# A change to a kernel

A Trainium2 kernel in raw Bass. Each change is traced through the code before it is run; then its result is given, and at the end why.

## The inputs

From the reference program:

~~~python
D_MODEL = 1024
BATCH = 1
SEQ = 256
DEPTH = 2
GRID_W = 64
CTX_LEN = 256
N_MIXERS = 2
N_HEADS = 16
N_KV_HEADS = 4
HEAD_DIM = D_MODEL // N_HEADS
GROUP = N_HEADS // N_KV_HEADS
Q_DIM = N_HEADS * HEAD_DIM
KV_DIM = N_KV_HEADS * HEAD_DIM
WINDOW = 128
BLOCK = 128
ROPE_THETA = 10000.0
ROPE_QUARTER = HEAD_DIM // 4
CONV_WIDTH = 3
D_FF = 2816
N_MOD = 9
RMS_EPS = 1e-6
NEG_INF = -1e30
HALF_STEP = 0.5
GROUP_WIDTH = 256
MIX_WIDTH = 4 * GROUP_WIDTH
Q_BLOCK = 128
EPS = 1e-6
A_HEADS = 4
A_HEAD_DIM = 64
IDX_HEADS = 8
IDX_DIM = 32
TOPK_MAX = 256
REL_BUCKETS = 32
REL_MAX_DIST = 128
B_HEADS = 4
B_KEY_DIM = 32
B_VAL_DIM = 64
B_GATE_RANK = 16
B_GATE_TAU = 16.0
B_CHUNK = 64
C_CHANNELS = 256
C_KERNEL = 31
D_HEADS = 4
D_Q_RANK = 256
D_KV_RANK = 128
D_NOPE = 64
D_ROPE = 32
D_V = 64
D_QK = D_NOPE + D_ROPE
IN_WIDTH = sum(IN_WIDTHS)
_drawn_inputs = setup_inputs
def setup_inputs(seed=0):
    out = dict(first_inputs(seed))
    for name, value in second_inputs(seed + 1).items():
        if name != "x":
            out[name + "_2"] = value
    return out
def setup_inputs(seed=0):
    import zlib
    import numpy as np
    out = dict(_drawn_inputs(seed))
    spreads = {}
    factors = {'attn_sink': 8.0,
     'a_q_norm_2': 8.0,
     'a_k_norm_2': 8.0,
     'b_gate_bias_2': 3.088,
     'b_out_norm_2': 3.081,
     'd_qa_norm_2': 8.0,
     'd_kva_norm_2': 4.753,
     'd_q_norm_2': 8.0,
     'd_k_norm_2': 8.0,
     'rel_bias_2': 2.851}
    for name, (base, spread) in spreads.items():
        noise = np.random.default_rng([zlib.crc32(name.encode()), seed]).standard_normal(out[name].shape)
        drawn = base * np.exp(spread * noise) if base else spread * noise
        out[name] = __import__('jax').numpy.asarray(drawn.astype(out[name].dtype))
    for name, factor in factors.items():
        out[name] = (out[name] * factor).astype(out[name].dtype)
    return out
~~~

## The kernel

This version passes the check below. Parts that the changes do not touch are left out, as marked.

~~~python
from contextlib import ExitStack
import numpy as np
import concourse.bass as bass
from concourse import mybir
F32 = mybir.dt.float32
F32R = mybir.dt.float32r
U32 = mybir.dt.uint32
ACT = mybir.ActivationFunctionType
ALU = mybir.AluOpType
AXX = mybir.AxisListType.X
P = 128
D = 1024
DC = D // P
T = 256
# ... lines 15 to 22 stand in the diff
def out_bank(d):
    return (d + 4) % 8
C_A, C_G = 0, 2
B_Q, B_K, B_V, B_G, B_R = 4, 5, 6, 8, 9
D_Q, D_KV, D_PE = 11, 13, 14
A_Q, A_K, A_V, I_Q, I_K, I_W = 15, 17, 19, 21, 23, 24
# ... lines 29 to 34 stand in the diff
    def add(kind, **k):
        plan.append((kind, dict(c) | k))
    def pre(N, coef):
# ... lines 38 to 40 left out
    def gu(N):
# ... lines 42 to 45 left out
    def out(N, nk):
        add("out", N=N, nk=nk)
        c["unit"] += nk
    def post(N, coef):
        add("post", N=N, coef=coef)
# ... lines 51 to 66 stand in the diff
                add("attn", N=N)
                c["unit"] += 12
                c["hid"] += DC
# ... lines 70 to 72 left out
    for l in range(2):
        for part in range(3):
# ... lines 75 to 78 left out
            else:
                add("mix", l=l)
                c["unit"] += N_IN + 2
                c["hid"] += DC
                out(T, DC)
            add("add", weight=1.0 if part == 1 else 0.5)
# ... lines 85 to 91 stand in the diff
    for name, n in [("g1", 12 * DC), ("g2", 6 * DC), ("convw", 3 * DC), ("bmod", 2 * NMOD * DC), ("sink", 16)] + [
            (f"{name}{l}", n) for l in range(2) for name, n in
            [("aq", 1), ("ak", 1), ("bg", 1), ("bo", 1), ("cw", 62), ("cb", 2), ("cn", 2), ("dqa", 2), ("dkva", 1),
             ("dq", 1), ("dk", 1)]]:
        VEC[name] = at
# ... lines 97 to 103 stand in the diff
            return ctx.enter_context(nc.sbuf_tensor(name, shape, dt))
        sems = {}
        def S(name):
            if name not in sems:
                sems[name] = es.enter_context(nc.semaphore(name))
            return sems[name]
# ... lines 110 to 118 stand in the diff
        y0 = sb("y0", [P, 2 * T])
        rt = sb("rt", [P, 2 * T])
        rstd = sb("rstd", [P, 2 * T])
# ... lines 122 to 127 stand in the diff
        epsc = sb("epsc", [P, 1])
        zc = sb("zc", [P, 1])
# ... lines 130 to 142 stand in the diff
            rl = sb("rl", [32, 4], F32, c1)
        with ExitStack() as c1:
            sb("conv_pad", [P, DC, 2 * T], F32, c1)
# ... lines 146 to 160 left out
        with ExitStack() as c1:
            Z = sb("Z", [P, N_IN, T], F32, c1)
# ... lines 163 to 166 left out
            cn_hi = sb("cn_hi", [P, 3, T], F32R, c1)
# ... lines 168 to 171 left out
            with ExitStack() as c2:
# ... lines 173 to 180 left out
                ST = sb("ST", [P, 3, 2 * P], F32, c2)
            with ExitStack() as c2:
# ... lines 183 to 188 left out
                LG = dt1
                PR = DV
# ... lines 191 to 199 left out
        CD, SD, scanm = (mtab[:, T * i:T * (i + 1)] for i in range(3))
# ... lines 201 to 236 stand in the diff
        def coef(c, t, v):
            l, part = c
# ... lines 239 to 241 left out
            return vec[:, at:at + 1], zc[:, 0:1]
        S_STEP = [0]
# ... lines 244 to 273 stand in the diff
                    pe.matmul(ps[:, 4, 0:N], ones, sq[:, t % 2, 0:N], start=(t == 0),
                              stop=(t == DC - 1)).then_inc(S("ss_done"), 1)
            def gu_pe(c):
                N, b = c["N"], c["unit"]
                pe.wait_ge(S("h_ready"), c["h"])
                with pe.Fori(0, FC // 2) as i:
# ... lines 280 to 285 stand in the diff
                def one(j, i, k, start, stop):
                    u, s, _ = unit(b + j, i)
                    pe.wait_ge(S("lo_ready"), u + 1)
                    pe.wait_ge(S("ulo_ready"), c["hid"] - nk + k + 3)
# ... lines 290 to 298 stand in the diff
                if nk == FC:
                    with pe.Fori(0, (nk - 4) // 4) as i:
                        for j in range(4):
                            one(2 + j, i, 4 * i + (2 + j), False, False)
                    first = 2 + (nk - 4) // 4 * 4
                else:
                    first = 2
                for k in range(first, nk):
                    one(k, 0, k, False, k == nk - 1)
# ... lines 308 to 320 stand in the diff
                for n in range(12):
# ... lines 322 to 365 left out
            def pair_slot(h):
                return 2 * (h % 2) + h // 2
            def mix_pe(c):
# ... lines 369 to 429 left out
                pe.matmul(ps[:, 6, :], bones64, sqm[:, 0:2, :].rearrange("p a t -> p (a t)"), start=True,
# ... lines 431 to 445 stand in the diff
                for n in range(4):
# ... lines 447 to 503 left out
                for qb in range(TT):
# ... lines 505 to 520 stand in the diff
                elif kind == "out":
# ... lines 522 to 533 left out
        def _(act):
# ... lines 535 to 538 left out
            def pre_act(c):
# ... lines 540 to 549 left out
                for t in range(DC):
                    act.wait_ge(S("tn_ready"), c["h"] + t + 1)
                    if c["h"] + t - 1 > 0:
                        act.wait_ge(S("h_ready"), c["h"] + t - 1)
                    for v, r in halves(N):
                        a, s = coef(c["coef"], t, v)
                        ins = act.activation(gt[:, t % 2, r], ut[:, t % 2, r], ACT.Identity, bias=s, scale=a)
                    ins.then_inc(S("hf_ready"), 1)
            def gu_act(c):
                N, b = c["N"], c["unit"]
                with act.Fori(0, FC // 2) as i:
                    for j in range(2):
                        split_hi(act, b + 2 * j + 2, i)
# ... lines 563 to 568 stand in the diff
                with act.Fori(0, full) as i:
                    for j in range(4):
                        split_hi(act, b + 2 + j, i)
                for k in range(4 * full, nk):
                    split_hi(act, b + 2 + k)
# ... lines 574 to 579 stand in the diff
                        act.wait_ge(S("y0_ready"), c["post_n"] + 1)
# ... lines 581 to 583 left out
                root(c, N, 1.0 / D)
# ... lines 585 to 603 stand in the diff
                act.dma_start(atab[:, :], attabs).then_inc(S("atab_loaded"), 16)
                for n in range(12):
                    split_hi(act, b + n + 2)
                    act.wait_ge(S("unit_done"), b + n + 1)
                    dst = AK[:, n, :] if n < 2 else AV[:, n - 2, :] if n < 4 else AQ[:, n - 4, :]
                    act.activation(dst, ps[:, n % 4, 0:2 * T if n < 4 else T], ACT.Copy).then_inc(S("w_evac"), 1)
                act.wait_ge(S("w_vt"), 1)
                for n in range(2):
                    act.activation(VV[:, :, P * n:P * (n + 1)],
                                   ps[:, 5 + n, :].rearrange("p (t v) -> p t v", t=4), ACT.Copy).then_inc(S("w_vv"), 1)
# ... lines 614 to 633 left out
            def mix_act(c):
# ... lines 635 to 702 left out
                def attend(q0, qb):
                    kc, n = P * (qb + 1), 4 * l + q0 + qb + 1
                    act.wait_ge(S("s_nm"), n)
                    for h in range(4):
                        ins = act.activation(PR[:, h, 0:kc], LG[:, h, 0:kc], ACT.Exp, bias=am[:, 4 + h:5 + h],
# ... lines 708 to 710 left out
                    for t in range(qb + 1):
                        ins = act.activation(PTm[:, t, :, P * qb:P * (qb + 1)],
# ... lines 713 to 731 left out
            act.dma_start(cv[:, :, :], cvec).then_inc(S("small_loaded"), 16)
            act.dma_start(vec[:, :], vecs).then_inc(S("small_loaded"), 16)
            act.dma_start(tabs[:, :], ctabs).then_inc(S("small_loaded"), 16)
# ... lines 735 to 761 stand in the diff
                elif kind == "out":
# ... lines 763 to 772 left out
        def _(dve):
# ... lines 774 to 777 left out
            def pre_dve(c):
                N, h = c["N"], c["h"]
                recip(c, N)
                def lo(t):
# ... lines 782 to 792 left out
            def gu_dve(c):
                N, b, hid = c["N"], c["unit"], c["hid"]
                with dve.Fori(0, FC // 2) as i:
                    for j in range(2):
                        split_lo(dve, b + 2 * j + 2, i)
                        split_lo(dve, b + 2 * j + 3, i)
                        dve.wait_ge(S("silu_done"), FC * c["ffn"] + 2 * i + (j + 1))
                        dve.wait_ge(S("unit_done"), b + 2 * j + 2 + 4 * i)
# ... lines 801 to 806 stand in the diff
                with dve.Fori(0, full) as i:
# ... lines 808 to 811 left out
            def post_dve(c):
                N = c["N"]
                l, part = c["coef"]
# ... lines 815 to 819 left out
                for t in range(DC):
# ... lines 821 to 825 left out
                    for v, r in halves(N):
                        ins = dve.scalar_tensor_tensor(xT[:, t, r], ut[:, t % 2, r], CG[:, l, part, t, v:v + 1],
                                                       xT[:, t, r], ALU.mult, ALU.add)
                    ins.then_inc(S("x_ready"), 1)
            def add_dve(c):
                dve.wait_ge(S("unit_done"), c["unit"])
                for t in range(DC):
                    dve.scalar_tensor_tensor(xT[:, t, 0:T], ps[:, out_bank(t), 0:T], c["weight"], xT[:, t, 0:T],
                                             ALU.mult, ALU.add).then_inc(S("x_ready"), 1)
# ... lines 835 to 848 stand in the diff
                    dve.wait_ge(S("cy_ready"), n + 1)
                    dve.wait_ge(S("cu_ready"), n + 1)
                    for m, o in ((0, 0), (2, 2)):
                        w = VEC["convw"] + DC * m + n
                        dve.scalar_tensor_tensor(cy[:, n % 2, :, :], cu[:, n % 2, :, o:o + T], vec[:, w:w + 1],
                                                 cy[:, n % 2, :, :], ALU.mult, ALU.add).then_inc(S("cy_tap"), 1)
                        dve.wait_ge(S("cy_tap"), 2 * n + (1 if o == 0 else 2))
# ... lines 856 to 861 stand in the diff
                    split_lo(dve, b + n + 2)
                dve.wait_ge(S("w_perm"), 1)
                dve.wait_ge(S("atab_loaded"), 16)
                for n in range(5):
                    dst = AK[:, :, 0:T] if n == 0 else AQ[:, 2 * n - 2:2 * n, :]
                    cs = ropeW[0 if n == 0 else 2].unsqueeze(1).broadcast_to([P, 2, T])
                    sn = ropeW[1 if n == 0 else 3].unsqueeze(1).broadcast_to([P, 2, T])
                    dve.tensor_tensor(rp1[:, n % 2], dst, cs, ALU.mult).then_inc(S("w_rp"), 1)
# ... lines 870 to 899 left out
                    dve.tensor_copy(ut[:, cc % 2, 0:T], ps[:, 4 + cc % 2, 0:T]).then_inc(S("gated"), 1)
# ... lines 901 to 908 left out
            def mix_dve(c):
                b, l, hid = c["unit"], c["l"], c["hid"]
                V = lambda name, i=0: vec[:, VEC[f"{name}{l}"] + i:VEC[f"{name}{l}"] + i + 1]
                def need(name, per, k):
                    dve.wait_ge(S(name), per * l + k)
                step = [S_STEP[0]]
# ... lines 915 to 943 left out
                for n in range(3):
                    r = rm[:, T:2 * T] if n == 2 else rm[:, 0:T]
                    g = V("dkva") if n == 2 else V("dqa", n)
                    ins = dve.scalar_tensor_tensor(cnf[:, n, :], Z[:, D_Q + n, :], g, r, ALU.mult, ALU.mult)
# ... lines 948 to 968 left out
                    dve.tensor_copy(ut[:, ch, 0:T], hc[:, ch, :]).then_inc(S("gated"), 1)
# ... lines 970 to 1023 left out
                    dve.tensor_tensor(ut[:, ch, 0:T], OB[:, ch, :], Z[:, B_R + ch, :], ALU.mult).then_inc(S("gated"), 1)
# ... lines 1025 to 1043 left out
                def attend(q0, qb, scale, bias):
# ... lines 1045 to 1060 left out
                    for h in range(4):
                        ins = dve.tensor_scalar(PR[:, h, 0:kc], PR[:, h, 0:kc], am[:, 12 + h:13 + h], None, ALU.mult)
# ... lines 1063 to 1068 left out
                        dve.tensor_copy(ut[:, ch, 0:T], ps[:, 6, T * ch:T * (ch + 1)]).then_inc(S("gated"), 1)
# ... lines 1070 to 1103 left out
                S_STEP[0] = step[0]
            dve.memset(epsc[:, :], EPS)
# ... lines 1106 to 1135 stand in the diff
                elif kind == "out":
                    out_dve(c)
# ... lines 1138 to 1148 left out
        def _(pool):
            pool.memset(stepper[:, 0:1], 0.0).then_inc(S("ulo_ready"), 1)
            pool.memset(stepper[:, 1:2], 0.0).then_inc(S("ulo_ready"), 1)
            def pre_pool(c):
                N, h = c["N"], c["h"]
                for t in range(DC):
                    pool.wait_ge(S("hf_ready"), h + t + 1)
                    pool.tensor_copy(h_hi[:, t, 0:N], gt[:, t % 2, 0:N]).then_inc(S("h_hi_ready"), 1)
            def split_hidden(c, k, par, N, hi, lo):
                pool.wait_ge(S("gated"), c["hid"] + k + 1)
                pool.tensor_copy(hi[:, k, 0:N], ut[:, par, 0:N]).then_inc(S("uhi_ready"), 1)
                pool.wait_ge(S("uhi_ready"), c["hid"] + k + 1)
                pool.tensor_tensor(lo[:, k, 0:N], ut[:, par, 0:N], hi[:, k, 0:N],
                                   ALU.subtract).then_inc(S("ulo_ready"), 1)
# ... lines 1163 to 1169 stand in the diff
                elif kind == "conv":
# ... lines 1171 to 1181 left out
def in_units(w, heads=None):
    k, n = w.shape
    return w.reshape(k // P, P, n // P, P).transpose(2, 1, 0, 3).reshape(n // P, P, k)
def out_units(w):
    return w.reshape(-1, P, D)
def head_of(chunk, half):
    return (2 * (chunk // 4) + half) * 4 + chunk % 4
def weight_stream(a):
    units = []
    HD = 64
    def ffn(gu, down):
        g, u = in_units(gu[:, :DFF]), in_units(gu[:, DFF:])
# ... lines 1194 to 1205 stand in the diff
            wo = a["attn_w_o"][0].reshape(16, HD, D)[order].reshape(1024, D)
            units.extend([in_units(w[:, 1024:]), in_units(q), out_units(wo)])
        ffn(a["ffn_w_gu"][l, 1], a["ffn_w_down"][l, 1])
    for l in range(2):
        ffn3(a["ffn1_gate_2"][l], a["ffn1_up_2"][l], a["ffn1_down_2"][l])
        w = a["w_in_2"][l]
        z = np.zeros((D, P), w.dtype)
        def put(at, first, width, n=1):
            m = z.copy()
            for j in range(n):
                m[:, at + j * width:at + (j + 1) * width] = w[:, first:first + width]
            return m
        parts = [w[:, 1848:2360], w[:, 1064:1576], put(0, 1576, 16), w[:, 1592:1848], w[:, 2360:2744],
                 put(64, 2744, 32), w[:, 0:1024], put(0, 1024, 32, 4), put(0, 1056, 8)]
        units.append(in_units(np.concatenate(parts, 1)))
        uq = np.zeros((2, P, 4, P), w.dtype)
        uq[..., :96] = a["d_uq_2"][l].reshape(2, P, 4, 96)
        units.append(uq.transpose(1, 0, 2, 3).reshape(1, P, D))
        ukv = np.zeros((P, D), w.dtype)
        ukv[:, :512] = a["d_ukv_2"][l]
        units.append(ukv[None])
        units.append(out_units(a["w_out_2"][l].reshape(4, 256, D)[ORDER].reshape(1024, D)))
        ffn3(a["ffn2_gate_2"][l], a["ffn2_up_2"][l], a["ffn2_down_2"][l])
    return np.concatenate(units, 0)
# ... lines 1230 to 1260 left out
def tables():
# ... lines 1262 to 1270 left out
    ctabs = np.concatenate([one, np.eye(P, dtype=f), b64, o96, rotation(0, 4, 16), rotation(64, 1, 16),
# ... lines 1272 to 1283 left out
    CD, SD = np.where(on, np.cos(ang), 1).astype(f), np.where(on, np.sin(ang), 0).astype(f)
# ... lines 1285 to 1291 left out
    mix = np.concatenate([CD, SD, scan, lev], 1)
# ... lines 1293 to 1295 left out
    onehot = (np.arange(32)[:, None] == buck[None]).astype(f)
    return [np.ascontiguousarray(m.astype(f)) for m in (ctabs, att, mix, onehot)]
def chunked(x):
    return x.T.reshape(DC, P, -1).transpose(1, 0, 2)
# ... lines 1300 to 1309 stand in the diff
def kernel(**inputs):
# ... lines 1311 to 1319 left out
~~~

## The check

Each version is built for the chip and then run in the instruction-level simulator with its race detector on. The run must end, and the outputs must be finite and agree with the reference within bounds. A version can fail by a data race, a semaphore race, a deadlock, NaN or inf, wrong values, a read of memory that it has not written, or a refusal by the build. The simulator fills memory that was never written with NaN and refuses most reads of bytes that still belong to an earlier tile.

## Change 1, to the kernel above

~~~diff
--- before.py
+++ after.py
@@ -15,8 +15,7 @@
 TT = T // P
 DFF = 2816
 FC = DFF // P
-RAW = 4
-SPLIT = 2
+RING = 4
 EPS = 1e-6
 NMOD = 9
 NEG = -1.0e30
@@ -29,6 +28,8 @@
 N_IN = 25
 KTAPS = 31
 LEVELS = 6
+MB = NMOD * D // 512
+MOD_CONV = MB - FC // 2
 def make_plan():
     plan = []
     c = dict(unit=0, norm=0, post=0, post_n=0, ffn=0, hid=0, h=0)
@@ -51,16 +52,24 @@
         c["norm"] += 1
         c["post"] += 1
         c["post_n"] += 1
+    add("mod")
+    c["unit"] += 4 * MB
     for l in range(2):
         for part in range(3):
             N = T if (l, part) == (1, 2) else 2 * T
             pre(2 * T if (l, part) == (1, 1) else N, (l, part))
-            if part != 1:
+            if (l, part) == (0, 0):
+                add("gu_mod", N=N)
+                c["unit"] += 4 * FC
+                c["ffn"] += 1
+                c["hid"] += FC
+                out(N, FC)
+            elif part != 1:
                 gu(N)
                 out(N, FC)
             elif l == 0:
                 add("conv", N=N)
-                c["unit"] += 3 * DC
+                c["unit"] += 3 * DC + 4 * MOD_CONV
                 c["hid"] += DC
                 out(N, DC)
             else:
@@ -85,7 +94,6 @@
             c["post"] += 1
     return plan, c["unit"], c["post"]
 PLAN, UNITS, NPOST = make_plan()
-DO = ("mod",)
 VEC = {}
 def vec_columns():
     at = 0
@@ -97,7 +105,7 @@
         at += n
     return at
 NVEC = vec_columns()
-def build(nc, xin, wst, wmod, cvec, vecs, ctabs, attabs, mixtabs, bup, relb, onehot, out):
+def build(nc, xin, wst, cvec, vecs, ctabs, attabs, mixtabs, bup, relb, onehot, out):
     es = ExitStack()
     with es:
         def sb(name, shape, dt=F32, ctx=es):
@@ -110,9 +118,7 @@
         xT = sb("xT", [P, DC, 2 * T])
         h_hi = sb("h_hi", [P, DC, 2 * T], F32R)
         h_lo = sb("h_lo", [P, DC, 2 * T], F32R)
-        raw = sb("raw", [P, RAW, D])
-        w_hi = sb("w_hi", [P, SPLIT, D], F32R)
-        w_lo = sb("w_lo", [P, SPLIT, D], F32R)
+        w_hi = sb("w_hi", [P, RING, D], F32R)
         gt = sb("gt", [P, 2, 2 * T])
         ut = sb("ut", [P, 2, 2 * T])
         sq = sb("sq", [P, 2, 2 * T])
@@ -122,6 +128,7 @@
         tabs = sb("tabs", [P, 6 * P + 3 * T])
         vec = sb("vec", [P, vecs.shape[1]])
         cv = sb("cv", [P, DC, 2])
+        cs = sb("cs", [P, DC, 4], F32R)
         MOD = sb("MOD", [P, 2, NMOD * DC, 2])
         CA = sb("CA", [P, 2, 3, DC, 2])
         CG = sb("CG", [P, 2, 3, DC, 2])
@@ -130,13 +137,15 @@
         stepper = sb("stepper", [P, 2])
         ones, ident, bones64, ones96, permW, permD = (tabs[:, P * i:P * (i + 1)] for i in range(6))
         caus1, caus0, bmask = (tabs[:, 6 * P + T * i:6 * P + T * (i + 1)] for i in range(3))
+        with ExitStack() as c1:
+            raw = sb("raw", [P, RING, D], F32, c1)
+        w_lo = sb("w_lo", [P, RING, D], F32R)
         biasA = sb("biasA", [P, 4, T])
         bupt = sb("bupt", [16, 2, P])
         with ExitStack() as c1:
             u_hi = sb("u_hi", [P, FC, 2 * T], F32R, c1)
             u_lo = sb("u_lo", [P, FC, 2 * T], F32R, c1)
         with ExitStack() as c1:
-            mraw = sb("mraw", [P, RAW, D], F32, c1)
             sqb = sb("sqb", [P, 4, 384], F32, c1)
             rbb = sb("rbb", [32, 4, P], F32, c1)
             oh = sb("oh", [32, 384], F32, c1)
@@ -201,36 +210,81 @@
         levm = mtab[:, 3 * T:(3 + LEVELS + 1) * T].rearrange("p (l k) -> p l k", l=LEVELS + 1)
         bandW = atab[:, 0:4 * T].rearrange("p (b k) -> p b k", b=2)
         skew = nc.dram_tensor("skew", (P, 4, 384), F32).ap()
+        mod_rows = nc.dram_tensor("mod_rows", (2, 4, NMOD * D), F32).ap()
         skewed = bass.AP(skew.tensor, 127, [[4 * 384 - 1, P], [384, 4], [1, T]])
         ropeW = [atab[:, 4 * T + T * i:4 * T + T * (i + 1)] for i in range(4)]
         ps = es.enter_context(nc.psum_tensor("ps", [P, 8, 512], F32))
-        def unit(b, i):
-            return b + 4 * i, b % 4, 16 * (b // 4 + 1) + 16 * i
-        def split_hi(act, b, i=0):
-            if isinstance(i, int) and b + 4 * i >= UNITS:
+        def unit(b, i, step=4):
+            return b + step * i, b % 4, 16 * (b // 4 + 1) + 4 * step * i
+        def split_hi(act, b, i=0, step=4):
+            if isinstance(i, int) and b + step * i >= UNITS:
                 return
-            u, s, landed = unit(b, i)
+            u, s, landed = unit(b, i, step)
             act.wait_ge(S(f"raw_landed{s}"), landed)
-            if not (isinstance(i, int) and b + 4 * i < SPLIT):
-                act.wait_ge(S("unit_done"), u - 1)
-            act.activation(w_hi[:, s % 2, :], raw[:, s, :], ACT.Copy).then_inc(S("hi_ready"), 1)
-        def split_lo(dve, b, i=0):
-            if isinstance(i, int) and b + 4 * i >= UNITS:
+            act.activation(w_hi[:, s, :], raw[:, s, :], ACT.Copy).then_inc(S("hi_ready"), 1)
+        def split_lo(dve, b, i=0, step=4):
+            if isinstance(i, int) and b + step * i >= UNITS:
                 return
-            u, s, _ = unit(b, i)
+            u, s, _ = unit(b, i, step)
             dve.wait_ge(S("hi_ready"), u + 1)
-            dve.tensor_tensor(w_lo[:, s % 2, :], raw[:, s, :], w_hi[:, s % 2, :],
+            dve.tensor_tensor(w_lo[:, s, :], raw[:, s, :], w_hi[:, s, :],
                               ALU.subtract).then_inc(S("lo_ready"), 1)
         def tile(pe, s, k, psum, hi, lo, start, stop):
             wh, wl = w_hi[:, s, P * k:P * (k + 1)], w_lo[:, s, P * k:P * (k + 1)]
             pe.matmul(psum, wh, hi, start=start, stop=False)
             pe.matmul(psum, wh, lo, start=False, stop=False)
             return pe.matmul(psum, wl, hi, start=False, stop=stop)
-        def in_unit(pe, b, i, bank, N, hi=h_hi, lo=h_lo):
-            u, s, _ = unit(b, i)
+        def mod_unit(pe, b, i, step, q, m):
+            u, s, _ = unit(b, i, step)
+            if q == 0:
+                pe.wait_ge(S("mod_evac"), m)
+            pe.wait_ge(S("lo_ready"), u + 1)
+            for k in range(2):
+                for part, w in enumerate((w_hi, w_lo)):
+                    mm = pe.matmul(ps[0:4, 6, :], cs[:, 2 * q + k, :], w[:, s, 512 * k:512 * (k + 1)],
+                                   start=(q + k + part == 0), stop=(q == 3 and k == 1 and part == 1))
+            mm.then_inc(S("unit_done"), 1)
+        def mod_evacuate(act, done, l, m, col):
+            act.wait_ge(S("unit_done"), done)
+            act.wait_ge(S("mod_stored"), 16 * m)
+            act.activation(y0[0:4, :], ps[0:4, 6, :], ACT.Copy).then_inc(S("mod_evac"), 1)
+            act.wait_ge(S("mod_evac"), m + 1)
+            act.dma_start(mod_rows[l, :, col], y0[0:4, :]).then_inc(S("mod_stored"), 16)
+        def mod_reload(act, l):
+            act.wait_ge(S("mod_stored"), 16 * MB * (l + 1))
+            act.dma_start(rstd[0:NMOD * DC, :].rearrange("n (r p) -> n r p", r=4),
+                          mod_rows[l].rearrange("r (n p) -> n r p", p=P)).then_inc(S("mod_loaded"), 16)
+        def mod_transpose(pe, l):
+            n = NMOD * DC
+            pe.wait_ge(S("mod_loaded"), 16 * (l + 1))
+            for r in range(4):
+                mm = pe.transpose(ps[:, 7, n * r:n * (r + 1)], rstd[0:n, P * r:P * (r + 1)], ident[0:n, 0:n])
+            mm.then_inc(S("mod_turned"), 1)
+        def mod_finish(dve, l):
+            n = NMOD * DC
+            dve.wait_ge(S("mod_turned"), l + 1)
+            by_part = ps[:, 7, 0:4 * n].rearrange("p (r n) -> p n r", r=4)
+            bm = vec[:, VEC["bmod"] + n * l:VEC["bmod"] + n * (l + 1)].unsqueeze(2).broadcast_to([P, n, 2])
+            dve.tensor_tensor(MOD[:, l], by_part[:, :, 0:2], bm, ALU.add).then_inc(S("mod_ready"), 1)
+            dve.wait_ge(S("mod_ready"), 2 * l + 1)
+            dve.tensor_tensor(MOD[:, l], MOD[:, l], by_part[:, :, 2:4], ALU.add).then_inc(S("mod_ready"), 1)
+            dve.wait_ge(S("mod_ready"), 2 * l + 2)
+            for part in range(3):
+                for v in range(2):
+                    g = VEC["g1"] + (l * 6 + 2 * part) * DC
+                    m = 3 * part * DC
+                    dve.scalar_tensor_tensor(CA[:, l, part, :, v], MOD[:, l, m + DC:m + 2 * DC, v], 1.0,
+                                             vec[:, g:g + DC], ALU.add, ALU.mult)
+                    ins = dve.scalar_tensor_tensor(CG[:, l, part, :, v], MOD[:, l, m + 2 * DC:m + 3 * DC, v],
+                                                   1.0 if part == 1 else 0.5, vec[:, g + DC:g + 2 * DC],
+                                                   ALU.mult, ALU.mult)
+            ins.then_inc(S("coef_ready"), 1)
+            dve.wait_ge(S("coef_ready"), l + 1)
+        def in_unit(pe, b, i, bank, N, step=4, hi=h_hi, lo=h_lo):
+            u, s, _ = unit(b, i, step)
             pe.wait_ge(S("lo_ready"), u + 1)
             for k in range(DC):
-                mm = tile(pe, s % 2, k, ps[:, bank, 0:N], hi[:, k, 0:N], lo[:, k, 0:N], k == 0, k == DC - 1)
+                mm = tile(pe, s, k, ps[:, bank, 0:N], hi[:, k, 0:N], lo[:, k, 0:N], k == 0, k == DC - 1)
             mm.then_inc(S("unit_done"), 1)
         def halves(N):
             return [(v, slice(T * v, T * (v + 1))) for v in range(N // T)]
@@ -244,30 +298,26 @@
         block = es.enter_context(nc.Block())
         @block.sync
         def _(sp):
-            for s in range(RAW):
+            for s in range(RING):
                 sp.dma_start(raw[:, s, :], wst[s]).then_inc(S(f"raw_landed{s}"), 16)
-            sp.dma_start(xT[:, :, :], xin).then_inc(S("x_loaded"), 16)
             with sp.Fori(1, UNITS // 4) as i:
-                for s in range(RAW):
-                    sp.wait_ge(S("lo_ready"), 4 * i + (s - 3))
+                for s in range(RING):
+                    sp.wait_ge(S("unit_done"), 4 * i + (s - 3))
                     sp.dma_start(raw[:, s, :], wst[4 * i + s]).then_inc(S(f"raw_landed{s}"), 16)
             for u in range(UNITS // 4 * 4, UNITS):
-                sp.wait_ge(S("lo_ready"), u - 3)
+                sp.wait_ge(S("unit_done"), u - 3)
                 sp.dma_start(raw[:, u % 4, :], wst[u]).then_inc(S(f"raw_landed{u % 4}"), 16)
             sp.wait_ge(S("x_ready"), DC * NPOST)
             sp.dma_start(out, xT[:, :, 0:T]).then_inc(S("stored"), 16)
             sp.wait_ge(S("stored"), 16)
         @block.tensor
         def _(pe):
-            def mod_pe():
-                pe.wait_ge(S("cs_ready"), 1)
-                with pe.Fori(0, 2 * NMOD * DC // 4) as i:
-                    for s in range(RAW):
-                        pe.wait_ge(S(f"mod_landed{s}"), 16 * i + 16)
-                        for k in range(DC):
-                            mm = pe.matmul(ps[:, 0, bass.ds(8 * i + 2 * s, 2)], mraw[:, s, P * k:P * (k + 1)],
-                                           cv[:, k, :], start=(k == 0), stop=(k == DC - 1))
-                        mm.then_inc(S("mod_done"), 1)
+            def mod_pe(c):
+                pe.wait_ge(S("cs_ready"), 2)
+                with pe.Fori(0, MB) as i:
+                    for q in range(4):
+                        mod_unit(pe, c["unit"] + q, i, 4, q, i)
+                mod_transpose(pe, 0)
             def stats(c, N):
                 for t in range(DC):
                     pe.wait_ge(S("sq_ready"), DC * c["norm"] + t + 1)
@@ -280,6 +330,14 @@
                     for j in range(2):
                         in_unit(pe, b + 2 * j, i, j, N)
                         in_unit(pe, b + 2 * j + 1, i, 2 + j, N)
+            def gu_mod_pe(c):
+                N, b = c["N"], c["unit"]
+                pe.wait_ge(S("h_ready"), c["h"])
+                with pe.Fori(0, FC // 2) as i:
+                    for j in range(2):
+                        for q in range(2):
+                            in_unit(pe, b + 4 * j + 2 * q, i, 2 * q + j, N, 8)
+                            mod_unit(pe, b + 4 * j + 2 * q + 1, i, 8, 2 * j + q, MB + i)
             def out_pe(c, kind):
                 N, b, nk = c["N"], c["unit"], c["nk"]
                 hi, lo = (h_hi, h_lo) if kind in ("attn", "mix") else (u_hi, u_lo)
@@ -290,9 +348,11 @@
                     for d in range(DC):
                         if start and d == 4:
                             pe.wait_ge(S("gated"), c["hid"])
-                        mm = tile(pe, s % 2, d, ps[:, out_bank(d), 0:N], hi[:, k, 0:N], lo[:, k, 0:N], start, stop)
+                        mm = tile(pe, s, d, ps[:, out_bank(d), 0:N], hi[:, k, 0:N], lo[:, k, 0:N], start, stop)
                     mm.then_inc(S("unit_done"), 1)
-                if kind != "gu":
+                if kind in ("gu_mod", "conv"):
+                    pe.wait_ge(S("mod_evac"), MB + FC // 2 if kind == "gu_mod" else 2 * MB)
+                if kind not in ("gu", "gu_mod"):
                     pe.wait_ge(S("gated"), c["hid"])
                 for k in range(2):
                     one(k, 0, k, k == 0, False)
@@ -308,13 +368,16 @@
             def conv_pe(c):
                 N, b = c["N"], c["unit"]
                 pe.wait_ge(S("h_ready"), c["h"])
-                for i in range(2):
-                    for j in range(4):
-                        n = 4 * i + j
-                        if n >= 2:
-                            pe.wait_ge(S("gated"), c["hid"] + n - 1)
-                        for m in range(3):
-                            in_unit(pe, b + 12 * i + 3 * j + m, 0, 3 * (j % 2) + m, N)
+                for n in range(DC):
+                    if n >= 2:
+                        pe.wait_ge(S("gated"), c["hid"] + n - 1)
+                    for m in range(3):
+                        in_unit(pe, b + 7 * n + (2 * m if n < MOD_CONV else m), 0, 3 * (n % 2) + m, N)
+                        if n < MOD_CONV:
+                            for q in ((0,), (1,), (2, 3))[m]:
+                                mod_unit(pe, b + 7 * n + m + 1 + q, 0, 4, q, 2 * MB - MOD_CONV + n)
+                mod_transpose(pe, 1)
+                pe.wait_ge(S("mod_ready"), 4)
             def attn_pe(c):
                 b, l = c["unit"], 0
                 pe.wait_ge(S("h_ready"), c["h"])
@@ -431,15 +494,14 @@
                           stop=True).then_inc(S("b_ss"), 1)
                 need("d_cn", 1, 1)
                 pe.wait_ge(S("lo_ready"), b + N_IN + 1)
-                s = (b + N_IN) % 2
                 for h in range(4):
                     for k in range(2):
-                        mm = tile(pe, s, 4 * k + h, ps[:, h // 2, T * (h % 2):T * (h % 2 + 1)], cn_hi[:, k, :],
+                        mm = tile(pe, (b + N_IN) % RING, 4 * k + h, ps[:, h // 2, T * (h % 2):T * (h % 2 + 1)], cn_hi[:, k, :],
                                   cn_lo[:, k, :], k == 0, k == 1)
                 mm.then_inc(S("unit_done"), 1)
                 pe.wait_ge(S("lo_ready"), b + N_IN + 2)
                 for h in range(4):
-                    mm = tile(pe, 1 - s, h, ps[:, 2 + h // 2, T * (h % 2):T * (h % 2 + 1)], cn_hi[:, 2, :],
+                    mm = tile(pe, (b + N_IN + 1) % RING, h, ps[:, 2 + h // 2, T * (h % 2):T * (h % 2 + 1)], cn_hi[:, 2, :],
                               cn_lo[:, 2, :], True, True)
                 mm.then_inc(S("unit_done"), 1)
                 need("d_sq", 1, 1)
@@ -505,16 +567,17 @@
                     attend(pair_slot, lambda h: QA[64 * (h % 2):64 * (h % 2) + 64, h // 2, :],
                            lambda h: QA[64 * (h % 2):64 * (h % 2) + 64, 2 + h // 2, :],
                            lambda t, h: VT[:, t, h // 2, 64 * (h % 2):64 * (h % 2) + 64], 2, qb)
-            if any(k == "mix" for k, _ in PLAN):
-                pe.wait_ge(S("rbb_ready"), 1)
-                for h in range(4):
-                    mm = pe.matmul(ps[:, 1 + pair_slot(h), 0:384], rbb[:, h, :], oh[:, :], start=True, stop=True)
-                mm.then_inc(S("bias_rows"), 1)
-            if "mod" in DO:
-                mod_pe()
+            pe.wait_ge(S("rbb_ready"), 1)
+            for h in range(4):
+                mm = pe.matmul(ps[:, 1 + pair_slot(h), 0:384], rbb[:, h, :], oh[:, :], start=True, stop=True)
+            mm.then_inc(S("bias_rows"), 1)
             prev = None
             for kind, c in PLAN:
-                if kind == "pre":
+                if kind == "mod":
+                    mod_pe(c)
+                elif kind == "gu_mod":
+                    gu_mod_pe(c)
+                elif kind == "pre":
                     stats(c, c["N"])
                 elif kind == "gu":
                     gu_pe(c)
@@ -563,6 +626,26 @@
                         act.wait_ge(S("unit_done"), b + 2 * j + 1 + 4 * i)
                         act.activation(gt[:, j, 0:N], ps[:, j, 0:N], ACT.Silu).then_inc(S("silu_done"), 1)
                         split_hi(act, b + 2 * j + 3, i)
+            def gu_mod_act(c):
+                N, b = c["N"], c["unit"]
+                with act.Fori(0, FC // 2) as i:
+                    for j in range(2):
+                        split_hi(act, b + 4 * j + 2, i, 8)
+                        act.wait_ge(S("unit_done"), b + 4 * j + 1 + 8 * i)
+                        act.activation(gt[:, j, 0:N], ps[:, j, 0:N], ACT.Silu).then_inc(S("silu_done"), 1)
+                        split_hi(act, b + 4 * j + 3, i, 8)
+                        split_hi(act, b + 4 * j + 4, i, 8)
+                        if j == 1:
+                            mod_evacuate(act, b + 8 + 8 * i, 1, MB + i, bass.ds(512 * i, 512))
+                        split_hi(act, b + 4 * j + 5, i, 8)
+            def mod_act(c):
+                b = c["unit"]
+                with act.Fori(0, MB) as i:
+                    for q in range(3):
+                        split_hi(act, b + q + 2, i)
+                    mod_evacuate(act, b + 4 + 4 * i, 0, i, bass.ds(512 * i, 512))
+                    split_hi(act, b + 5, i)
+                mod_reload(act, 0)
             def out_act(c):
                 b, nk = c["unit"], c["nk"]
                 full = (nk // 4) if b + nk + 2 <= UNITS else nk // 4 - 1
@@ -574,6 +657,8 @@
             def post_act(c):
                 N, n = c["N"], c["norm"]
                 act.wait_ge(S("unit_done"), c["unit"])
+                if c["coef"] == (0, 0):
+                    act.wait_ge(S("mod_stored"), 16 * (MB + FC // 2))
                 act.activation(y0[:, 0:N], ps[:, 4, 0:N], ACT.Copy).then_inc(S("y0_ready"), 1)
                 for t in range(DC):
                     if t == 0:
@@ -585,19 +670,27 @@
             def conv_act(c):
                 b = c["unit"]
                 for n in range(DC):
-                    split_hi(act, b + 3 * n + 2)
-                    split_hi(act, b + 3 * n + 3)
-                    act.wait_ge(S("unit_done"), b + 3 * n + 2)
+                    first = b + 7 * n
+                    split_hi(act, first + 2)
+                    split_hi(act, first + 3)
+                    act.wait_ge(S("unit_done"), first + (3 if n < MOD_CONV else 2))
                     if n >= 2:
                         act.wait_ge(S("cu_ready"), n - 1)
                     act.activation(gt[:, n % 2, :], ps[:, 3 * (n % 2) + 1, :], ACT.Copy).then_inc(S("cg_ready"), 1)
-                    split_hi(act, b + 3 * n + 4)
+                    for q in range(4, 8 if n < MOD_CONV else 5):
+                        split_hi(act, first + q)
                     act.wait_ge(S("cu_ready"), n + 1)
                     if n >= 2:
                         act.wait_ge(S("gated"), c["hid"] + n - 1)
                     w = VEC["convw"] + DC + n
                     act.activation(cy[:, n % 2, :, :], cu[:, n % 2, :, 1:T + 1], ACT.Copy,
                                    scale=vec[:, w:w + 1]).then_inc(S("cy_ready"), 1)
+                    if n < MOD_CONV:
+                        m = 2 * MB - MOD_CONV + n
+                        mod_evacuate(act, first + 7, 1, m, slice(512 * (m - MB), 512 * (m - MB + 1)))
+                        split_hi(act, first + 8)
+                    if n == MOD_CONV - 1:
+                        mod_reload(act, 1)
             def attn_act(c):
                 b = c["unit"]
                 act.wait_ge(S("unit_done"), b)
@@ -735,27 +828,26 @@
             act.dma_start(bupt[:, :, :], bup).then_inc(S("small_loaded"), 16)
             act.dma_start(rl[:, :], relb).then_inc(S("small_loaded"), 16)
             act.dma_start(oh[:, :], onehot).then_inc(S("small_loaded"), 16)
+            act.dma_start(xT[:, :, :], xin).then_inc(S("x_loaded"), 16)
             act.wait_ge(S("small_loaded"), 96)
             act.wait_ge(S("init"), 1)
-            act.activation(cv[:, :, :], cv[:, :, :], ACT.Silu).then_inc(S("cs_ready"), 1)
-            if "mod" in DO:
-                for s in range(RAW):
-                    act.dma_start(mraw[:, s, :], wmod[s]).then_inc(S(f"mod_landed{s}"), 16)
-                with act.Fori(1, 2 * NMOD * DC // 4) as i:
-                    for s in range(RAW):
-                        act.wait_ge(S("mod_done"), 4 * i + (s - 3))
-                        act.dma_start(mraw[:, s, :], wmod[4 * i + s]).then_inc(S(f"mod_landed{s}"), 16)
-            if any(k == "mix" for k, _ in PLAN):
-                act.wait_ge(S("bias_rows"), 1)
-                act.activation(sqb[:, :, :], ps[:, 1:5, 0:384], ACT.Copy).then_inc(S("bias_copied"), 1)
-                act.wait_ge(S("bias_copied"), 1)
-                act.dma_start(skew, sqb[:, :, :]).then_inc(S("skew_stored"), 16)
-                act.wait_ge(S("skew_stored"), 16)
-                act.dma_start(biasA[:, :, :], skewed).then_inc(S("bias_loaded"), 16)
+            act.activation(cv[:, :, :], cv[:, :, :], ACT.Silu).then_inc(S("cv_ready"), 1)
+            act.wait_ge(S("cv_ready"), 1)
+            act.activation(cs[:, :, 0:2], cv[:, :, :], ACT.Copy).then_inc(S("cs_ready"), 1)
+            act.wait_ge(S("bias_rows"), 1)
+            act.activation(sqb[:, :, :], ps[:, 1:5, 0:384], ACT.Copy).then_inc(S("bias_copied"), 1)
+            act.wait_ge(S("bias_copied"), 1)
+            act.dma_start(skew, sqb[:, :, :]).then_inc(S("skew_stored"), 16)
             split_hi(act, 0)
             split_hi(act, 1)
             for kind, c in PLAN:
-                if kind == "pre":
+                if kind == "mod":
+                    mod_act(c)
+                    act.wait_ge(S("skew_stored"), 16)
+                    act.dma_start(biasA[:, :, :], skewed).then_inc(S("bias_loaded"), 16)
+                elif kind == "gu_mod":
+                    gu_mod_act(c)
+                elif kind == "pre":
                     pre_act(c)
                 elif kind == "gu":
                     gu_act(c)
@@ -801,6 +893,19 @@
                         dve.wait_ge(S("ulo_ready"), hid + 2 * i + (j + 1))
                         dve.tensor_tensor(ut[:, j, 0:N], gt[:, j, 0:N], ps[:, 2 + j, 0:N],
                                           ALU.mult).then_inc(S("gated"), 1)
+            def gu_mod_dve(c):
+                N, b, hid = c["N"], c["unit"], c["hid"]
+                with dve.Fori(0, FC // 2) as i:
+                    for j in range(2):
+                        split_lo(dve, b + 4 * j + 2, i, 8)
+                        split_lo(dve, b + 4 * j + 3, i, 8)
+                        split_lo(dve, b + 4 * j + 4, i, 8)
+                        dve.wait_ge(S("silu_done"), FC * c["ffn"] + 2 * i + (j + 1))
+                        dve.wait_ge(S("unit_done"), b + 4 * j + 3 + 8 * i)
+                        dve.wait_ge(S("ulo_ready"), hid + 2 * i + (j + 1))
+                        dve.tensor_tensor(ut[:, j, 0:N], gt[:, j, 0:N], ps[:, 2 + j, 0:N],
+                                          ALU.mult).then_inc(S("gated"), 1)
+                        split_lo(dve, b + 4 * j + 5, i, 8)
             def out_dve(c):
                 b, nk = c["unit"], c["nk"]
                 full = (nk // 4) if b + nk + 2 <= UNITS else nk // 4 - 1
@@ -835,14 +940,15 @@
             def conv_dve(c):
                 b, hid = c["unit"], c["hid"]
                 for n in range(DC):
-                    for m in range(2, 5):
-                        split_lo(dve, b + 3 * n + m)
+                    first = b + 7 * n
+                    for m in range(2, 8 if n < MOD_CONV else 5):
+                        split_lo(dve, first + m)
                     if n == 0:
                         dve.memset(cu[:, :, :, 0:1], 0.0)
                         dve.memset(cu[:, :, :, T + 1:T + 2], 0.0).then_inc(S("cu_zero"), 1)
                         dve.wait_ge(S("cu_zero"), 1)
                     dve.wait_ge(S("cg_ready"), n + 1)
-                    dve.wait_ge(S("unit_done"), b + 3 * n + 3)
+                    dve.wait_ge(S("unit_done"), first + (5 if n < MOD_CONV else 3))
                     dve.tensor_tensor(cu[:, n % 2, :, 1:T + 1], gt[:, n % 2, :].rearrange("p (v t) -> p v t", v=2),
                                       ps[:, 3 * (n % 2) + 2, :].rearrange("p (v t) -> p v t", v=2),
                                       ALU.mult).then_inc(S("cu_ready"), 1)
@@ -856,6 +962,9 @@
                     dve.wait_ge(S("ulo_ready"), hid + n + 1)
                     dve.tensor_tensor(ut[:, n % 2, :], cy[:, n % 2, :, :].rearrange("p v t -> p (v t)"),
                                       ps[:, 3 * (n % 2), :], ALU.mult).then_inc(S("gated"), 1)
+                    if n < MOD_CONV:
+                        split_lo(dve, first + 8)
+                mod_finish(dve, 1)
             def attn_dve(c):
                 b, hid = c["unit"], c["hid"]
                 for n in range(12):
@@ -1106,30 +1215,19 @@
             dve.memset(zc[:, :], 0.0).then_inc(S("init"), 1)
             dve.wait_ge(S("small_loaded"), 96)
             dve.tensor_copy(rbb[:, :, :], rl[:, :].unsqueeze(2).broadcast_to([32, 4, P])).then_inc(S("rbb_ready"), 1)
-            if "mod" in DO:
-                dve.wait_ge(S("mod_done"), 2 * NMOD * DC)
-                dve.wait_ge(S("small_loaded"), 96)
-                bm = vec[:, VEC["bmod"]:VEC["bmod"] + 2 * NMOD * DC]
-                dve.tensor_tensor(MOD[:, :, :, :].rearrange("p l n v -> p (l n) v"),
-                                  ps[:, 0, 0:4 * NMOD * DC].rearrange("p (n v) -> p n v", v=2),
-                                  bm.unsqueeze(2).broadcast_to([P, 2 * NMOD * DC, 2]), ALU.add).then_inc(S("mod_ready"), 1)
-                dve.wait_ge(S("mod_ready"), 1)
-                for l in range(2):
-                    for part in range(3):
-                        for v in range(2):
-                            g = VEC["g1"] + (l * 6 + 2 * part) * DC
-                            m = 3 * part * DC
-                            dve.scalar_tensor_tensor(CA[:, l, part, :, v], MOD[:, l, m + DC:m + 2 * DC, v], 1.0,
-                                                     vec[:, g:g + DC], ALU.add, ALU.mult)
-                            ins = dve.scalar_tensor_tensor(CG[:, l, part, :, v], MOD[:, l, m + 2 * DC:m + 3 * DC, v],
-                                                           1.0 if part == 1 else 0.5, vec[:, g + DC:g + 2 * DC],
-                                                           ALU.mult, ALU.mult)
-                ins.then_inc(S("coef_ready"), 1)
-                dve.wait_ge(S("coef_ready"), 1)
+            dve.wait_ge(S("cs_ready"), 1)
+            dve.tensor_tensor(cs[:, :, 2:4], cv[:, :, :], cs[:, :, 0:2], ALU.subtract).then_inc(S("cs_ready"), 1)
             split_lo(dve, 0)
             split_lo(dve, 1)
             for kind, c in PLAN:
-                if kind == "pre":
+                if kind == "mod":
+                    with dve.Fori(0, MB) as i:
+                        for q in range(4):
+                            split_lo(dve, c["unit"] + q + 2, i)
+                    mod_finish(dve, 0)
+                elif kind == "gu_mod":
+                    gu_mod_dve(c)
+                elif kind == "pre":
                     pre_dve(c)
                 elif kind == "gu":
                     gu_dve(c)
@@ -1163,7 +1261,7 @@
             for kind, c in PLAN:
                 if kind == "pre":
                     pre_pool(c)
-                elif kind == "gu":
+                elif kind in ("gu", "gu_mod"):
                     with pool.Fori(0, FC // 2) as i:
                         for j in range(2):
                             split_hidden(c, 2 * i + j, j, c["N"], u_hi, u_lo)
@@ -1194,12 +1292,25 @@
         units.extend([np.stack([g, u], 1).reshape(2 * FC, P, D), out_units(down)])
     def ffn3(gate, up, down):
         units.extend([np.stack([in_units(gate), in_units(up)], 1).reshape(2 * FC, P, D), out_units(down)])
+    def mod_blocks(l):
+        return a["w_mod"][l].reshape(4, 2, P, MB, 512).transpose(3, 0, 2, 1, 4).reshape(MB, 4, P, D)
+    mod1 = mod_blocks(1)
+    units.append(mod_blocks(0).reshape(-1, P, D))
     for l in range(2):
-        ffn(a["ffn_w_gu"][l, 0], a["ffn_w_down"][l, 0])
         if l == 0:
-            w = in_units(a["conv_w_in"][0]).reshape(3, DC, P, D).transpose(1, 0, 2, 3).reshape(3 * DC, P, D)
-            units.extend([w, out_units(a["conv_w_out"][0])])
+            w = a["ffn_w_gu"][0, 0]
+            gu = np.stack([in_units(w[:, :DFF]), in_units(w[:, DFF:])], 1).reshape(FC // 2, 4, P, D)
+            units.extend([np.stack([gu, mod1[:FC // 2]], 2).reshape(-1, P, D), out_units(a["ffn_w_down"][0, 0])])
+            w = in_units(a["conv_w_in"][0]).reshape(3, DC, P, D).transpose(1, 0, 2, 3)
+            for n in range(DC):
+                if n < MOD_CONV:
+                    m = mod1[FC // 2 + n]
+                    units.append(np.stack([w[n][0], m[0], w[n][1], m[1], w[n][2], m[2], m[3]]))
+                else:
+                    units.append(w[n])
+            units.append(out_units(a["conv_w_out"][0]))
         else:
+            ffn(a["ffn_w_gu"][l, 0], a["ffn_w_down"][l, 0])
             w = a["attn_w_qkv"][0]
             order = [head_of(c, h) for c in range(8) for h in range(2)]
             q = w[:, :1024].reshape(D, 16, HD)[:, order].reshape(D, 1024)
@@ -1300,10 +1411,9 @@
 def host(a):
     a = {k: np.asarray(v) for k, v in a.items()}
     ctabs, att, mix, onehot = tables()
-    wm = np.concatenate([in_units(a["w_mod"][l]) for l in range(2)], 0)
     return dict(
         xin=np.ascontiguousarray(np.concatenate([chunked(a["x"][0]), chunked(a["ctx"][0])], 2)),
-        wst=weight_stream(a), wmod=wm,
+        wst=weight_stream(a),
         cvec=np.ascontiguousarray(np.stack([cols(a["c"]), cols(a["c_ctx"])], 2)),
         vecs=vectors(a), ctabs=ctabs, attabs=att, mixtabs=mix,
         bup=np.ascontiguousarray(a["b_gate_up_2"].transpose(1, 0, 2)), relb=a["rel_bias_2"], onehot=onehot)
~~~

### Trace

1. Hunks in order.
- Constants: RAW and SPLIT become RING=4. MB = 9216/512 = 18, MOD_CONV = 18-11 = 7.
- Plan: new "mod" (72 units) and "gu_mod" (88 units); conv takes 24+28 = 52 units.
- Buffers: `w_hi` has 4 slots, `raw` is freed before `w_lo` of equal size is allocated, `cs` is new, `mraw` goes.
- Splits use slot s, and `unit` takes a step. New mod helpers use bank 6, bank 7, `y0`, `rstd`, DRAM `mod_rows`, and semaphores mod_evac, mod_stored, mod_loaded, mod_turned, mod_ready.
- SP waits on unit_done. The PE, ACT and DVE loops for mod, gu_mod and conv change, as do the mix slots, start-up order, pool kind and host packing.

2. Space. Before: raw 16384 + w_hi 8192 + w_lo 8192 = 32768 bytes. After: w_hi 16384 + one shared 16384 = 32768. `cs` adds 128 bytes per partition, and an overlay branch loses 16384. Growth is negligible.

3. Does sharing `raw` and `w_lo` corrupt a slot? For unit u, ACT reads raw[s] and increments hi_ready. DVE waits hi_ready u+1, then writes w_lo[s] over raw[s], element on element. PE waits lo_ready u+1. SP refills for u with `unit_done >= u-3`: at i=1, s=0 that is 1, so unit 0 is finished; at u=50 it is 47, so unit 46 is finished. Reads by ACT, DVE and PE all precede that value. `w_hi[s]` is rewritten only after raw_landed, which follows the same wait, so the removed `unit_done >= u-1` on ACT is replaced for these buffers.

4. Did that removed wait order anything else? In attn, evacuation has its own `unit_done >= b+n+1`, and PE reaches bank n%4 again at unit n+4, whose split follows that evacuation on ACT. gu, post and add have explicit waits. The mix evacuation lines are left out.

5. Landing counts. Step 8: u = b+8i, landed = 16(b//4+1)+32i, two refills per slot per trip. Step 4 gives +16i. Both match.

6. Start-up cycle? ACT loads six small inputs (96), makes `cv`, waits cv_ready, writes cs[0:2] (cs_ready 1). DVE waits small_loaded, fills rbb, waits cs_ready 1, writes cs[2:4] (2). PE waits rbb_ready, then increments bias_rows, then waits cs_ready 2. ACT waits bias_rows after its cs work. No loop. The attn local `cs` in DVE lives inside its own function and does not shadow the tensor outside it.

7. mod loop, trip 0. PE unit 0 needs mod_evac 0 and lo 1; units 1 to 3 follow. ACT splits 2, 3, 4, then waits unit_done 4, which needs lo only through unit 3. Split 4 needs unit_done 1. ACT stores `y0`, then splits 5. Trip 17: waits unit_done 72 and mod_stored 272, ends with split 73. DVE's last split is 17*4+5 = 73. PE's next q==0 waits mod_evac i before bank 6 is restarted, so ACT and PE do not share the bank.

8. Arithmetic of the block. Host axes (MB, q, p, k, 512) give rhs columns 512k, matched by cs chunk 2q+k. Rows 0,1 carry the high part and 2,3 the remainder, each times w_hi+w_lo. `start` is true once (q=k=part=0). Output [4,512] fp32 is one 2 KiB bank. Reload gives rstd[n, 128r+p]; each transpose takes [72,128] with a 72x72 identity to [128,72]; 4*72 = 288 columns fit. DVE adds r 0:2, then 2:4, with one PSUM input per instruction. mod_ready runs 1, 2, then 3, 4, as waited. Four transposes each with a start in bank 7 clear bits and not data, as the Trainium skill's PSUM page says, and nothing accumulates there.

9. DRAM order. The reload waits mod_stored 16*18 = 288 for l=0 and 576 for l=1, so all stores are complete. A single store is in flight, since each evacuation waits 16*m.

10. gu_mod. Per trip the units are g0,m0,u0,m1,g1,m2,u1,m3; the host stack matches. PE banks are 2q+j: g in j, u in 2+j. ACT j=0 waits unit_done b+1+8i, j=1 waits b+5+8i. DVE waits b+3 and b+7. Evacuation waits b+8+8i with splits already through b+8. Could PE overwrite bank 0 before silu? Unit b+8+8i needs split +4 of j=1, after both silus. Bank 2 at b+10 follows DVE's multiply in program order. For `gt[:,0]` the next silu needs that same unit b+8 finished; its split_lo follows the j=0 multiply. Last trip: split b+89, so units 88 and 89 are ready for out.

11. Out after gu_mod writes bank 6 at d=2. `pe.wait_ge(S("mod_evac"), MB + FC // 2)` = 29 closes it. `post_act` waits mod_stored 464 before rewriting `y0`.

12. conv. n=0: PE uses in +0, mod +1, in +2, mod +3, in +4, mod +5, +6; the seven-entry stack agrees. n=6 starts at b+42; n=7 starts at b+49 with three units, total 52. Block index 29+n runs 29..35, and mod_evac 29 is already there at n=0. ACT waits first+3 (unit first+2 is m=1), DVE waits first+5 (m=2 at first+4); for n=7, 2 and 3. Splits: ACT +2,+3, copy, +4..+7, evacuate, +8. Split +7 needs unit_done first+4, obtainable with lo through first+3. DVE issues +2..+7, then multiplies, then +8. PE's next mod unit first+8 waits for that, while the multiply needs only units of block n. No cycle. Last: split +4 at n=7 is b+53, the second out unit.

13. End of conv. Reload at n=6 waits 576, which is 36 stores. It overwrites `rstd`, whose pre readers precede h_ready and therefore the unit_done waits. PE transposes on mod_loaded 32 and waits mod_ready 4. DVE reaches mod_finish after its last multiply, which does not need the transpose. Then out can take bank 7; bank 6 is guarded by mod_evac 36.

14. Coefficients. pre_act reads CA after tn_ready, which DVE issues after coef_ready. Layer 1 is finished before its first pre.

15. Bias path. `sqb` stays unwritten until the hidden split of gu_mod, after ACT waits skew_stored. biasA loads after that wait.

16. Mix slots: (b+25)%4 and (b+26)%4 match `unit`. The new `step` parameter sits before hi in `in_unit`; all printed calls stop at N. Added units 72+44+28 = 144 = 36 blocks of 4. Host keys drop wmod as build does; the launch lines are left out.

17. Weighing. No count failed. The riskiest new access is DVE writing `w_lo` over `raw` and SP refilling it; `sp.wait_ge(S("unit_done"), 4 * i + (s - 3))` closes it. Remaining risk lies in unprinted mix lines and builder rules for the 4-column F32R matmul. The forecast is a pass.

Verdict before the run: it passes the check (chance of passing: 83 in 100).

### Result

The version passed the check.

## Why change 1 passed

A near version failed with a data race:

~~~text
PsumBankConflict: PSUM bank conflict (core 0): PE WRITE(ps) and the earlier Activation READ(ps) both use PSUM bank 6, partitions 0-31, and nothing orders them: the earlier instruction is Activation instruction #278 and engine PE is only synchronized with Activation instructions through #277.
Prior Instruction I-8330 : ACT Activation wait:S[mod_stored]>=R[Activation_tmp_8327] out=[dt.float32@y0_set:[[512, 4], [1, 512]]] in=[dt.float32@ps_set+3072:[[4096, 4], [1, 512]], 0, 1, 0] func=ActivationFunctionType.Copy  update:S[mod_evac]++1
[cut]
~~~

From that version to this one (the hunks that bear on the fault; 19 others are left out):

~~~diff
--- before.py
+++ after.py
@@ -352,6 +349,8 @@
                         if start and d == 4:
                             pe.wait_ge(S("gated"), c["hid"])
-                        mm = tile(pe, s % 2, d, ps[:, out_bank(d), 0:N], hi[:, k, 0:N], lo[:, k, 0:N], start, stop)
+                        mm = tile(pe, s, d, ps[:, out_bank(d), 0:N], hi[:, k, 0:N], lo[:, k, 0:N], start, stop)
                     mm.then_inc(S("unit_done"), 1)
+                if kind in ("gu_mod", "conv"):
+                    pe.wait_ge(S("mod_evac"), MB + FC // 2 if kind == "gu_mod" else 2 * MB)
                 if kind not in ("gu", "gu_mod"):
                     pe.wait_ge(S("gated"), c["hid"])
~~~

The weak place is PSUM bank 6. `mod_unit` accumulates there, `mod_evacuate` reads it on ACT, and `out_pe` then writes `out_bank(2)`, which is 6. After `gu_mod`, the first out unit (offset 88) waits before d = 2 only for its `lo_ready` and for `ulo_ready` of the first hidden chunk, which is split early in the phase. Its `split_hi` stands before the last `mod_evacuate` in ACT's order, so its data can be ready while that read still runs. The added `pe.wait_ge(S("mod_evac"), MB + FC // 2 if kind == "gu_mod" else 2 * MB)` holds PE for 18 + 11 = 29 evacuations, and for 36 after conv.

The near version lacked that wait. Its message names an ACT Copy from bank 6 to `y0` with a register-held `mod_stored` wait, hence in a loop, and PE synchronized only through #277. The PE instruction is not printed; likely it is the d = 2 matmul of the first out unit after `gu_mod`. The race on that pair follows from the code and the message. The Trainium skill's PSUM page adds that two engines on one bank and quadrant at once raise a hardware error.

The shared `raw`/`w_lo` bytes hold because SP now waits `S("unit_done")`, which follows the ACT, DVE and PE reads of the slot.

The trace in hindsight. The forecast was right. Step 11 decided it: it found out's write to bank 6 at d = 2 and closed it with the wait at 29, the line the near version lacked. Step 3 closed the new memory sharing with SP's wait.

Step 16 is false in "all printed calls stop at N": `in_unit(pe, b + 4 * j + 2 * q, i, 2 * q + j, N, 8)` passes 8 as `step`. This is harmless, since that is the new parameter's position.

Steps 13 and 14 rest partly on left-out lines for the readers of `rstd` and for `tn_ready`. The pass settles, for the simulator, the doubts of step 17 about the mix lines and the 4-column F32R matmul.

To carry over. When a change gives a PSUM bank a new reader on another engine, find the next phase's first write to that bank and check that it waits for the last read; a data-ready wait whose split stands before that read does not order it.
